# A change to a kernel

A Trainium2 kernel in raw Bass for eight cores. Each change is traced through the code before it is run; then its result is given, and at the end why.

## The inputs

From the reference program:

~~~python
D_MODEL = 1024
BATCH = 8
SEQ = 4096
DEPTH = 2
D_CONV = D_MODEL
CONV_WIDTH = 3
RET_HEADS = 4
RET_QK_DIM = 128
RET_V_DIM = 256
RET_QK = RET_HEADS * RET_QK_DIM
RET_V = RET_HEADS * RET_V_DIM
CHUNK = 128
ROPE_BASE = 10000.0
D_FF = 4 * D_MODEL
EPS = 1e-6
MAX_START = 1024
IN_SIZES = (D_CONV, D_CONV, D_CONV, RET_QK, RET_QK, RET_V, RET_V, D_MODEL, D_MODEL)
D_IN = 3 * D_CONV + 2 * RET_QK + 2 * RET_V + 2 * D_MODEL
def setup_inputs(seed: int = 0) -> dict:
    key = jax.random.key(seed)
    ks = jax.random.split(key, 14)
    f32 = jnp.float32
    def dense(k, fan_in, fan_out):
        return jax.random.normal(k, (DEPTH, fan_in, fan_out), f32) * (fan_in ** -0.5)
    def gain(k, shape):
        return 1.0 + 0.02 * jax.random.normal(k, shape, f32)
    x = jax.random.normal(ks[0], (BATCH, SEQ, D_MODEL), f32)
    start = jax.random.randint(ks[1], (BATCH, 1), 0, MAX_START, dtype=jnp.int32)
    positions = (start + jnp.arange(SEQ, dtype=jnp.int32)[None, :]).astype(jnp.int32)
    return {
        "x": x,
        "positions": positions,
        "norm_mix": gain(ks[2], (DEPTH, D_MODEL)),
        "w_in": dense(ks[3], D_MODEL, D_IN),
        "conv_w": jax.random.normal(ks[4], (DEPTH, CONV_WIDTH, D_CONV), f32) * (CONV_WIDTH ** -0.5),
        "w_conv_out": dense(ks[5], D_CONV, D_MODEL),
        "ret_norm": gain(ks[6], (DEPTH, RET_V)),
        "w_ret_out": dense(ks[7], RET_V, D_MODEL),
        "w_o": dense(ks[8], D_MODEL, D_MODEL),
        "norm_mlp": gain(ks[9], (DEPTH, D_MODEL)),
        "w_up": dense(ks[10], D_MODEL, D_FF),
        "w_down": dense(ks[11], D_FF, D_MODEL),
        "norm_final": gain(ks[12], (D_MODEL,)),
    }
~~~

## The kernel

This version passes the check below. Parts that the changes do not touch are left out, as marked.

~~~python
import numpy as np
from collections import deque
from contextlib import ExitStack
import concourse.bass as bass
import concourse.mybir as mybir
from concourse.bass_utils import run_bass_kernel_spmd
F32 = mybir.dt.float32
BF16 = mybir.dt.bfloat16
I32 = mybir.dt.int32
AF = mybir.ActivationFunctionType
ALU = mybir.AluOpType
PI = float(np.pi)
P = 128
T = 1024
TH = 512
G = 4
NCH = 8
D = 1024
L = 2
H = 4
EPS = 1e-6
NB = 7
NBLK = 38
O_CB, O_CC, O_CU, O_Q, O_K, O_V, O_G, O_GA, O_GB = 0, 1024, 2048, 3072, 3584, 4096, 5120, 6144, 7168
C_ID = 0
C_MASK = 128
C_DQ = 640
C_DK = 644
C_INVF = 648
C_MH = 712
NCONST = 716
GC = [float((1.0 - 2.0 ** (-5.0 - h)) ** 128.0) for h in range(4)]
PL = 48
P_NF = L * PL
NPAR = P_NF + 1024
B_CONV, B_PROJ, B_E, B_WO, B_MLP = 0, 6, 12, 20, 22
CONV = ("cc", "cu", "cb")
PROJ = ("q", "k", "v0", "v1", "g0", "g1")
MERGE = ("ga", "gb", "yc", "yr")
def layer_blocks():
# ... lines 41 to 46 left out
    for q in range(2):
        blocks += [("w_in", 0, O_GA + q * 512), ("w_in", 0, O_GB + q * 512),
                   ("w_conv_out", 0, q * 512), ("w_ret_out", 0, q * 512)]
    for cb in range(2):
        blocks.append(("w_o", 0, cb * 512))
    for hf in range(2):
        for j in range(4):
            blocks.append(("w_up", 0, (hf * 4 + j) * 512))
        for cb in range(2):
            for kg in range(2):
                blocks.append(("w_down", (hf * 16 + kg * 8) * 128, cb * 512))
    assert len(blocks) == NBLK
    return blocks
class Count:
    def __init__(self, sem):
        self.sem = sem
        self.n = 0
        self.at = {}
    def mark(self, event, by=1):
        self.n += by
        self.at[event] = self.n
class Banks:
    def __init__(self):
        self.order = deque(range(8))
        self.turns = [0] * 8
        self.at = {}
    def take(self, group):
        b = self.order.popleft()
        t = self.turns[b]
        self.turns[b] += 1
        self.at[group] = (b, t)
        self.order.append(b)
        return b, t
def beside_conv(p, l, c, part):
    s = []
    if p == 0:
        if part == "cb":
            if c == 0:
                s = [("presq", p, 1, 0), ("pre", p, 1, 0), ("presq", p, 1, 1), ("pre", p, 1, 1)]
            elif c < 3:
                s = [("tr", p, 1, c - 1), ("presq", p, 1, c + 1), ("pre", p, 1, c + 1)]
            else:
                s = [("tr", p, 1, 2), ("tr", p, 1, 3)]
    elif l == 0:
        if (c, part) == (0, "cc"):
            s = [("presq", p, 1, 2)]
        elif (c, part) == (0, "cb"):
            s = [("tr", p, 1, 1), ("pre", p, 1, 2)]
        elif (c, part) == (1, "cb"):
            s = [("tr", p, 1, 2)]
        elif (c, part) == (2, "cc"):
            s = [("presq", p, 1, 3)]
        elif (c, part) == (2, "cu"):
            s = [("pre", p, 1, 3)]
        elif (c, part) == (3, "cc"):
            s = [("tr", p, 1, 3)]
    elif (c, part) == (0, "cu"):
        s = [("tr", p, 1, 3)]
    return s
def pass_steps(it, l, ntiles):
    p = it * L + l
    last = p + 1 == ntiles * L
    s = []
    if p == 0:
        s += [("ldx", 0, a, g) for a in range(2) for g in range(G)]
        for g in range(G):
            s += [("presq", 0, 0, g), ("pre", 0, 0, g), ("tr", 0, 0, g)]
        s.append(("trig", 0))
    for q in range(2):
        for a in range(2):
            for c in range(4 * q, 4 * q + 4):
                for part in ("cc", "cu", "cb"):
                    s.append((part, p, a, c))
                    if (q, a) == (0, 0):
                        s += beside_conv(p, l, c, part)
    s.append(("st0", p))
    for n in range(NCH):
        s.append(("q", p, n))
        if n > 0:
            s.append(("S", p, n - 1))
        s += [("rot", p, n), ("k", p, n), ("v0", p, n), ("v1", p, n)]
        if n > 1:
            s.append(("E", p, n - 2))
        if n > 0:
            s += [("D", p, n - 1), ("O", p, n - 1), ("N", p, n - 1)]
        s.append(("g0", p, n))
        s.append(("T", p, n))
        if n > 0:
            s += [("M", p, n - 1), ("gate", p, n - 1)]
# ... lines 136 to 183 left out
def build(ntiles=4):
    S_TOK = ntiles * T
    nc = bass.Bass("TRN2", target_bir_lowering=False)
    x_d = nc.dram_tensor("x", [S_TOK, D], F32, kind="ExternalInput").ap()
    pos_d = nc.dram_tensor("pos", [P, S_TOK // P], I32, kind="ExternalInput").ap()
    cst_d = nc.dram_tensor("cst", [P, NCONST], F32, kind="ExternalInput").ap()
    par_d = nc.dram_tensor("par", [P, NPAR], F32, kind="ExternalInput").ap()
    wd = {
        "w_in": nc.dram_tensor("w_in", [L, D, 8192], F32, kind="ExternalInput").ap(),
        "w_conv_out": nc.dram_tensor("w_conv_out", [L, D, D], F32, kind="ExternalInput").ap(),
        "w_ret_out": nc.dram_tensor("w_ret_out", [L, D, D], F32, kind="ExternalInput").ap(),
        "w_o": nc.dram_tensor("w_o", [L, D, D], F32, kind="ExternalInput").ap(),
        "w_up": nc.dram_tensor("w_up", [L, D, 4096], F32, kind="ExternalInput").ap(),
        "w_down": nc.dram_tensor("w_down", [L, 4096, D], F32, kind="ExternalInput").ap(),
    }
    out_d = nc.dram_tensor("out", [S_TOK, D], F32, kind="ExternalOutput").ap()
    wbf_d = nc.dram_tensor("wbf", [L * NBLK * P, 4096], BF16).ap()
    LB = layer_blocks()
    NBF = L * NBLK
    NSTREAM = ntiles * L * NBLK
    steps = [s for it in range(ntiles) for l in range(L) for s in pass_steps(it, l, ntiles)]
    with ExitStack() as st:
        def sb(name, shape, dt):
            return st.enter_context(nc.sbuf_tensor("sb_" + name, shape, dt))
        def sem(name):
            return st.enter_context(nc.semaphore(name))
        cst = sb("cst", [P, NCONST], F32)
        par = sb("par", [P, NPAR], F32)
        ident = sb("ident", [P, P], BF16)
        x_sb = [sb("x%d" % a, [P, G, D], F32) for a in range(2)]
# ... lines 214 to 222 left out
        fin = [uni[:, g * 2048:(g + 1) * 2048].bitcast(F32) for g in range(G)]
# ... lines 224 to 243 left out
        rstd = sb("rstd", [P, 2, G], F32)
        ssq2 = sb("ssq2", [P, 2, G], F32)
        rstd2 = sb("rstd2", [P, 2, G], F32)
        ps = [st.enter_context(nc.psum_tensor("bk%d" % i, [P, 512], F32)) for i in range(8)]
# ... lines 248 to 252 left out
        bank = banks.at
        const_in = Count(sem("const_in"))
        param_in = Count(sem("param_in"))
        pos_in = Count(sem("pos_in"))
        x_in = [[Count(sem("x_in%d%d" % (a, g))) for g in range(G)] for a in range(2)]
        slot_full = [Count(sem("slot_full%d" % i)) for i in range(NB)]
        slot_cast = [Count(sem("slot_cast%d" % i)) for i in range(NB)]
        slot_kept = [Count(sem("slot_kept%d" % i)) for i in range(NB)]
        out_done = [Count(sem("out_done%d" % i)) for i in range(G)]
        setup_done = Count(sem("setup_done"))
        ssq_done = Count(sem("ssq_done"))
        ms_done = Count(sem("ms_done"))
        rstd_done = Count(sem("rstd_done"))
        xs_done = Count(sem("xs_done"))
        ssq2_done = Count(sem("ssq2_done"))
# ... lines 268 to 270 left out
        halo_in = Count(sem("halo_in"))
        halo_out = Count(sem("halo_out"))
        tap_done = Count(sem("tap_done"))
        q_scaled = Count(sem("q_scaled"))
        rot_mul = Count(sem("rot_mul"))
        rot_done = Count(sem("rot_done"))
        sig_done = Count(sem("sig_done"))
        v_part = Count(sem("v_part"))
        st_step = Count(sem("st_step"))
        stbf_done = Count(sem("stbf_done"))
        bn_step = Count(sem("bn_step"))
        gn_pow = Count(sem("gn_pow"))
        gn_done = Count(sem("gn_done"))
        nrm_done = Count(sem("nrm_done"))
        gated_done = Count(sem("gated_done"))
        merged_done = Count(sem("merged_done"))
        sqp_done = Count(sem("sqp_done"))
        sqv_done = Count(sem("sqv_done"))
        fin_act = Count(sem("fin_act"))
        fin_dve = Count(sem("fin_dve"))
        def is_cast(i):
            return i < NBF or (i < 2 * NBF and i % 2 == 1)
        def is_kept(i):
            return is_cast(i) and i // NBF == i % 2
        def evac(group):
            b, t = bank[group]
            return bank_free[b], t + 1
        def made(group):
            b, t = bank[group]
            return bank_full[b], t + 1
        def landed(i):
            k = slot_cast[i % NB] if i in slot_cast[i % NB].at else slot_full[i % NB]
            return k.sem, k.at[i]
        last_use = {}
        tm_read = [None, None]
        up_order = [(a, blk * 4 + j) for a, blk in ((0, 0), (0, 1), (1, 0), (1, 1), (0, 2), (0, 3), (1, 2), (1, 3))
                    for j in range(4)]
        up_place = {aj: r for r, aj in enumerate(up_order)}
        conv_place = {(a, c): c // 4 * 8 + a * 4 + c % 4 for a in range(2) for c in range(8)}
        conv_order = {i: ac for ac, i in conv_place.items()}
        def tensor_program():
            pe = nc.tensor
            fresh = set()
            def weights(i, group):
                if i not in fresh:
                    fresh.add(i)
                    pe.wait_ge(*landed(i))
                last_use[i] = group
                return wring[i % NB]
            def by_feature(group, w, quarter, src, first=None, second=None):
                b, t = banks.take(group)
                if t:
                    pe.wait_ge(bank_free[b], t)
                for kc in range(8):
                    if kc == 0 and first is not None:
                        pe.wait_ge(*first)
                    if kc == 4 and second is not None:
                        pe.wait_ge(*second)
                    ins = pe.matmul(ps[b][:, :], lhsT=w[:, kc * 512 + quarter * P: kc * 512 + (quarter + 1) * P],
                                    rhs=src[:, kc, :], start=(kc == 0), stop=(kc == 7))
                ins.then_inc(bank_full[b], 1)
            def by_token(group, ws, src, g):
                b, t = banks.take(group)
                if t:
                    pe.wait_ge(bank_free[b], t)
                n = 8 * len(ws)
                for i in range(n):
                    ins = pe.matmul(ps[b][:, :], lhsT=src[:, i, g * P:(g + 1) * P],
                                    rhs=ws[i // 8][:, (i % 8) * 512:(i % 8 + 1) * 512], start=(i == 0), stop=(i == n - 1))
                ins.then_inc(bank_full[b], 1)
            def to_features(group, src, half):
                b, t = banks.take(group)
                if t:
                    pe.wait_ge(bank_free[b], t)
                tp = ps[b][:].bitcast(BF16)
                for j in range(4):
                    c = half * 4 + j
                    ins = pe.transpose(out=tp[:, j * P:(j + 1) * P], in_=src[:, c * P:(c + 1) * P], identity=ident[:])
                ins.then_inc(bank_full[b], 1)
            for s in steps:
                kind = s[0]
                if kind in ("tr", "tr2"):
                    p, a, g = s[1:]
                    if s == ("tr", 0, 0, 0):
                        pe.wait_ge(setup_done.sem, setup_done.at["ident"])
                    pe.wait_ge(xs_done.sem, xs_done.at[("raw" if kind == "tr2" else "pre", p, a, g)])
                    for half in range(2):
                        to_features((kind, p, a, g, half), tm[g % 2], half)
                    tm_read[g % 2] = (kind, p, a, g, 1)
                elif kind in CONV:
                    p, a, c = s[1:]
                    w = weights(p * NBLK + B_CONV + c // 4 * 3 + CONV.index(kind), s)
                    if c == 0 and kind == "cc":
                        by_feature(s, w, c % 4, hT[a], evac(("tr", p, a, 3, 0)), evac(("tr", p, a, 3, 1)))
                    else:
                        by_feature(s, w, c % 4, hT[a])
                elif kind in PROJ:
                    p, n = s[1:]
                    w = weights(p * NBLK + B_PROJ + PROJ.index(kind), s)
                    by_token(s, [w], hT[n // G], n % G)
                elif kind == "T":
                    p, n = s[1:]
                    b, t = banks.take(s)
                    if t:
                        pe.wait_ge(bank_free[b], t)
                    pe.wait_ge(rot_done.sem, rot_done.at[("k", p, n)])
                    tp = ps[b][:].bitcast(BF16)
                    for h in range(H):
# ... lines 379 to 461 left out
        def scalar_program():
            act = nc.scalar
            for s in steps:
                kind = s[0]
                if kind == "trig":
                    it = s[1]
                    yield
                    act.wait_ge(ang_step.sem, ang_step.at[(it, "clamped")])
                    if it > 0:
                        act.wait_ge(*evac(("k", it * L - 1, NCH - 1)))
                    act.activation(out=sinb[:].rearrange("p g i -> p (g i)"), in_=scr[3][:], func=AF.Sin).then_inc(trig_done.sem, 1)
                    trig_done.mark((it, "sin"))
                    act.activation(out=cosb[:].rearrange("p g i -> p (g i)"), in_=scr[4][:], func=AF.Sin).then_inc(trig_done.sem, 1)
                    trig_done.mark((it, "cos"))
                elif kind in ("presq", "finsq"):
                    t_, a, g = s[1:]
                    if kind == "presq" and t_ % L == 0:
                        act.wait_ge(x_in[a][g].sem, x_in[a][g].at[t_ // L])
                    else:
                        pp = t_ * L + L - 1 if kind == "finsq" else t_ - 1
                        act.wait_ge(*evac(("down", pp, 1, a, g, 1)))
                    if ssq_done.n:
                        act.wait_ge(ssq_done.sem, ssq_done.n)
                    if ssq2_done.n:
                        act.wait_ge(ssq2_done.sem, ssq2_done.n)
                    act.activation(out=junk[:], in_=x_sb[a][:, g, :], func=AF.Square, accum_out=ssq[:, a, g:g + 1]).then_inc(
                        ssq_done.sem, 1)
                    ssq_done.mark(s)
                elif kind == "pre":
                    t_, a, g = s[1:]
                    act.wait_ge(rstd_done.sem, rstd_done.at[("presq", t_, a, g)])
                    if tm_read[g % 2] is not None:
                        act.wait_ge(*made(tm_read[g % 2]))
                    act.activation(out=tm[g % 2][:], in_=x_sb[a][:, g, :], func=AF.Copy, scale=rstd[:, a, g:g + 1]).then_inc(
                        xs_done.sem, 1)
                    xs_done.mark(s)
                elif kind == "final":
                    it, a, g = s[1:]
                    act.wait_ge(rstd_done.sem, rstd_done.at[("finsq", it, a, g)])
                    if out_done[g].n:
                        act.wait_ge(out_done[g].sem, out_done[g].n)
                    act.activation(out=fin[g], in_=x_sb[a][:, g, :], func=AF.Copy, scale=rstd[:, a, g:g + 1]).then_inc(
                        fin_act.sem, 1)
                    fin_act.mark(s)
                elif kind == "raw":
                    p, a, g = s[1:]
                    act.wait_ge(*evac(("wo", p, a, g, 1)))
                    act.wait_ge(*made(tm_read[g % 2]))
                    act.activation(out=tm[g % 2][:], in_=x_sb[a][:, g, :], func=AF.Copy).then_inc(xs_done.sem, 1)
                    xs_done.mark(s)
                elif kind == "sq2":
                    p, a, g = s[1:]
                    act.wait_ge(ssq_done.sem, ssq_done.n)
                    if ssq2_done.n:
                        act.wait_ge(ssq2_done.sem, ssq2_done.n)
                    act.activation(out=junk[:], in_=x_sb[a][:, g, :], func=AF.Square, accum_out=ssq2[:, a, g:g + 1]).then_inc(
                        ssq2_done.sem, 1)
                    ssq2_done.mark((p, a, g))
                elif kind == "cc":
                    p, a, c = s[1:]
                    i = conv_place[(a, c)]
                    b, t = bank[s]
                    act.wait_ge(bank_full[b], t + 1)
                    if i >= 2:
                        act.wait_ge(*evac(("cu", p) + conv_order[i - 2]))
                    elif p == 0:
                        act.wait_ge(trig_done.sem, trig_done.at[(0, "cos")])
                    act.activation(out=scr[i % 2][:], in_=ps[b][:, :], func=AF.Copy).then_inc(bank_free[b], 1)
                elif kind == "q":
                    p, n = s[1:]
                    b, t = bank[s]
                    act.wait_ge(bank_full[b], t + 1)
                    if rot_mul.n:
                        act.wait_ge(rot_mul.sem, rot_mul.n)
                    for h in range(H):
                        ins = act.activation(out=q32[:, h * P:(h + 1) * P], in_=ps[b][:, h * P:(h + 1) * P], func=AF.Copy,
                                             scale=cst[:, C_DQ + h:C_DQ + h + 1])
                        if h < H - 1:
# ... lines 540 to 558 left out
                elif kind in ("g0", "g1"):
# ... lines 560 to 563 left out
                    if n > 0:
                        act.wait_ge(*evac((kind, p, n - 1)))
                    act.activation(out=scr[i][:], in_=ps[b][:, :], func=AF.Sigmoid).then_inc(sig_done.sem, 1)
                    sig_done.mark(s)
                elif kind == "T":
                    p, n = s[1:]
                    b, t = bank[s]
                    act.wait_ge(bank_full[b], t + 1)
                    act.activation(out=qkT[n % 2], in_=ps[b][:].bitcast(BF16)[:, 0:1024], func=AF.Copy).then_inc(bank_free[b], 1)
                elif kind == "st0":
                    p = s[1]
# ... lines 575 to 579 left out
                    else:
                        act.wait_ge(setup_done.sem, setup_done.at["states"])
                    act.activation(out=stbf[0][:], in_=st32[p % L][:].rearrange("p h v -> p (h v)"), func=AF.Copy).then_inc(
                        stbf_done.sem, 1)
                    stbf_done.mark((p, 0))
                elif kind == "D":
                    p, n = s[1:]
                    if n < NCH - 1:
# ... lines 588 to 591 left out
                        act.activation(out=stbf[(n + 1) % 2][:], in_=st32[p % L][:].rearrange("p h v -> p (h v)"),
                                       func=AF.Copy).then_inc(stbf_done.sem, 1)
                        stbf_done.mark((p, n + 1))
                elif kind == "M":
# ... lines 596 to 608 left out
                elif kind in ("ga", "gb"):
# ... lines 610 to 615 left out
                    elif n == 2:
                        act.wait_ge(*evac(("g0" if kind == "ga" else "g1", p, NCH - 1)))
                    else:
                        act.wait_ge(rot_done.sem, rot_done.at[("rot" if n == 0 else "k", p, NCH - 1)])
                    i = 2 * (n % 3) + (kind == "gb")
                    act.activation(out=scr[i][:], in_=ps[b][:, :], func=AF.Sigmoid).then_inc(bank_free[b], 1)
                elif kind == "up":
                    p, hf, a, j = s[1:]
# ... lines 624 to 629 left out
                    elif r == 0 and hf == 1 and (p // L + 1, "cos") in trig_done.at and p % L == L - 1:
                        act.wait_ge(trig_done.sem, trig_done.at[(p // L + 1, "cos")])
                    act.activation(out=scr[r % 6][:], in_=ps[b][:, :], func=AF.Relu).then_inc(bank_free[b], 1)
                yield
        def vector_program():
# ... lines 635 to 648 left out
            for s in steps:
                kind = s[0]
                if kind == "trig":
# ... lines 652 to 659 left out
                    dve.tensor_tensor(out=angf[:].rearrange("p (g i) -> p g i", g=NCH),
                                      in0=posf[:, it * NCH:(it + 1) * NCH].unsqueeze(2).to_broadcast([P, NCH, 64]),
                                      in1=cst[:, C_INVF:C_INVF + 64].unsqueeze(1).to_broadcast([P, NCH, 64]),
                                      op=ALU.mult).then_inc(ang_step.sem, 1)
                    ang_step.mark((it, "angle"))
                    dve.wait_ge(ang_step.sem, ang_step.at[(it, "angle")])
                    dve.tensor_scalar(out=angk, in0=angf[:], scalar1=1.0 / (2 * PI), scalar2=None, op0=ALU.mult).then_inc(ang_step.sem, 1)
                    ang_step.mark((it, "turns"))
                    dve.wait_ge(ang_step.sem, ang_step.at[(it, "turns")])
                    dve.tensor_copy(out=angm[:], in_=angk).then_inc(ang_step.sem, 1)
                    ang_step.mark((it, "float"))
                    dve.wait_ge(ang_step.sem, ang_step.at[(it, "float")])
                    dve.scalar_tensor_tensor(out=sin_a[:], in0=angm[:], scalar=-2 * PI, in1=angf[:], op0=ALU.mult, op1=ALU.add).then_inc(
                        ang_step.sem, 1)
                    ang_step.mark((it, "rest"))
                    dve.wait_ge(ang_step.sem, ang_step.at[(it, "rest")])
                    dve.tensor_scalar(out=angm[:], in0=sin_a[:], scalar1=PI, scalar2=-2 * PI, op0=ALU.is_gt, op1=ALU.mult).then_inc(
                        ang_step.sem, 1)
                    ang_step.mark((it, "over"))
                    dve.wait_ge(ang_step.sem, ang_step.at[(it, "over")])
                    dve.tensor_tensor(out=sin_a[:], in0=sin_a[:], in1=angm[:], op=ALU.add).then_inc(ang_step.sem, 1)
                    ang_step.mark((it, "sin"))
                    dve.wait_ge(ang_step.sem, ang_step.at[(it, "sin")])
                    dve.tensor_scalar(out=cos_a[:], in0=sin_a[:], scalar1=0.5 * PI, scalar2=None, op0=ALU.add).then_inc(
                        ang_step.sem, 1)
                    ang_step.mark((it, "shifted"))
                    dve.wait_ge(ang_step.sem, ang_step.at[(it, "shifted")])
                    dve.tensor_scalar(out=angm[:], in0=cos_a[:], scalar1=PI, scalar2=-2 * PI, op0=ALU.is_gt, op1=ALU.mult).then_inc(
                        ang_step.sem, 1)
                    ang_step.mark((it, "over2"))
                    dve.wait_ge(ang_step.sem, ang_step.at[(it, "over2")])
                    dve.tensor_tensor(out=cos_a[:], in0=cos_a[:], in1=angm[:], op=ALU.add).then_inc(ang_step.sem, 1)
                    ang_step.mark((it, "cos"))
                    dve.wait_ge(ang_step.sem, ang_step.at[(it, "cos")])
                    dve.tensor_scalar(out=sin_a[:], in0=sin_a[:], scalar1=-PI, scalar2=PI, op0=ALU.max, op1=ALU.min).then_inc(ang_step.sem, 1)
                    ang_step.mark((it, "sin_clamped"))
                    dve.tensor_scalar(out=cos_a[:], in0=cos_a[:], scalar1=-PI, scalar2=PI, op0=ALU.max, op1=ALU.min).then_inc(ang_step.sem, 1)
                    ang_step.mark((it, "clamped"))
                elif kind == "final":
                    g = s[3]
                    dve.wait_ge(fin_act.sem, fin_act.at[s])
                    dve.tensor_tensor(out=fin[g], in0=fin[g], in1=par[:, P_NF:P_NF + D], op=ALU.mult).then_inc(fin_dve.sem, 1)
                    fin_dve.mark(s)
                elif kind in ("tr", "tr2", "E"):
                    if kind == "E":
                        p, n = s[1:]
                        a, g = divmod(n, G)
                        gain, dst, group = p % L * PL + 8, hid[a][:, 8:16, :], ("E", p, n)
                    else:
                        p, a, g = s[1:]
                        gain, dst, group = p % L * PL + (0 if kind == "tr" else 16), hT[a], s
                    for half in range(2):
                        b, t = bank[group + (half,)]
                        dve.wait_ge(bank_full[b], t + 1)
                        dve.tensor_tensor(
                            out=dst[:, half * 4:half * 4 + 4, g * P:(g + 1) * P],
                            in0=ps[b][:].bitcast(BF16)[:, 0:512].rearrange("p (j t) -> p j t", j=4),
                            in1=par[:, gain + half * 4:gain + half * 4 + 4].unsqueeze(2).to_broadcast([P, 4, P]),
                            op=ALU.mult).then_inc(bank_free[b], 1)
                elif kind == "cu":
                    p, a, c = s[1:]
                    i = conv_place[(a, c)]
# ... lines 722 to 724 left out
                    w = p % L * PL + 24 + c * 3
                    b, t = bank[s]
                    dve.wait_ge(bank_full[b], t + 1)
                    dve.wait_ge(*evac(("cc", p, a, c)))
                    if n >= 2:
                        dve.wait_ge(halo_out.sem, n - 1)
                    dve.tensor_tensor(out=z[:, 2:TH + 2], in0=ps[b][:, :], in1=scr[i % 2][:], op=ALU.mult).then_inc(bank_free[b], 1)
                    dve.wait_ge(bank_free[b], t + 1)
                    if i >= 2:
                        dve.wait_ge(*evac(("cb", p) + conv_order[i - 2]))
                    dve.tensor_scalar(out=acc[:], in0=z[:, 2:TH + 2], scalar1=par[:, w + 2:w + 3], scalar2=None, op0=ALU.mult).then_inc(
                        tap_done.sem, 1)
                    tap_done.mark((n, 2))
                    dve.wait_ge(tap_done.sem, tap_done.at[(n, 2)])
                    dve.wait_ge(halo_in.sem, n + 1)
                    dve.scalar_tensor_tensor(out=acc[:], in0=z[:, 1:TH + 1], scalar=par[:, w + 1:w + 2], in1=acc[:],
                                             op0=ALU.mult, op1=ALU.add).then_inc(tap_done.sem, 1)
                    tap_done.mark((n, 1))
                    dve.wait_ge(tap_done.sem, tap_done.at[(n, 1)])
                    dve.scalar_tensor_tensor(out=acc[:], in0=z[:, 0:TH], scalar=par[:, w:w + 1], in1=acc[:],
                                             op0=ALU.mult, op1=ALU.add).then_inc(tap_done.sem, 1)
                    tap_done.mark((n, 0))
                elif kind == "cb":
# ... lines 748 to 751 left out
                    dve.wait_ge(tap_done.sem, tap_done.at[(p * 16 + i, 0)])
                    dve.tensor_tensor(out=hid[a][:, c, :], in0=ps[b][:, :], in1=scr[2 + i % 2][:], op=ALU.mult).then_inc(bank_free[b], 1)
                elif kind in ("rot", "k"):
                    p, n = s[1:]
                    if kind == "rot":
                        i, src = 0, q32
                        dve.wait_ge(*evac(("q", p, n)))
                        if n == 0:
                            dve.wait_ge(*evac(("cb", p, 1, 7)))
                            dve.wait_ge(trig_done.sem, trig_done.at[(p // L, "cos")])
                    else:
# ... lines 763 to 782 left out
                elif kind in ("g0", "g1"):
# ... lines 784 to 792 left out
                    dve.tensor_tensor(out=gg_bf[n % 2][:, gb * 512:(gb + 1) * 512], in0=ps[b][:, :], in1=scr[4 + gb][:],
                                      op=ALU.mult).then_inc(bank_free[b], 1)
                elif kind == "S":
                    p, n = s[1:]
                    b, t = bank[s]
                    dve.wait_ge(bank_full[b], t + 1)
                    dve.tensor_tensor(out=sT[n % 2][:], in0=ps[b][:, :], in1=maskT, op=ALU.mult).then_inc(bank_free[b], 1)
                elif kind == "D":
                    p, n = s[1:]
# ... lines 802 to 814 left out
                elif kind == "N":
# ... lines 816 to 822 left out
                    if nrm_done.n >= 2 * 2:
                        dve.wait_ge(*evac(("O", p, n - 2, 1) if n >= 2 else ("O", p - 1, NCH - 2 + n, 1)))
                    for h in range(H):
                        dve.wait_ge(bn_step.sem, bn_step.at[(p, n, "stats", h)])
# ... lines 827 to 830 left out
                    bn_step.mark((p, n, "var"))
                    dve.tensor_scalar(out=gn_b[k2][:], in0=mv[:, :, 0], scalar1=-1.0, scalar2=None, op0=ALU.mult).then_inc(bn_step.sem, 1)
                    bn_step.mark((p, n, "mean"))
                elif kind in ("yc", "yr"):
# ... lines 835 to 837 left out
                    dve.wait_ge(bank_full[b], t + 1)
                    dve.wait_ge(*evac(("ga" if kind == "yc" else "gb", p, a, c)))
                    dve.tensor_tensor(out=scr[i][:], in0=ps[b][:, :], in1=scr[i][:], op=ALU.mult).then_inc(bank_free[b], 1)
                elif kind == "wo":
                    p, a, g, cb = s[1:]
# ... lines 843 to 846 left out
                elif kind == "up":
                    p, hf, a, j = s[1:]
                    r = up_place[(a, j)]
                    if r % 2 == 1:
                        dve.wait_ge(*evac(s))
                        dve.tensor_tensor(out=hid[a][:, j, :], in0=scr[r % 6][:], in1=scr[r % 6][:], op=ALU.mult).then_inc(
                            sqv_done.sem, 1)
                        sqv_done.mark((p, hf, a, j))
                elif kind == "down":
                    p, hf, a, g, cb = s[1:]
                    b, t = bank[s]
                    xa = x_sb[a][:, g, cb * 512:(cb + 1) * 512]
                    dve.wait_ge(bank_full[b], t + 1)
                    if hf == 0 and cb == 0 and g == 0:
                        dve.wait_ge(ssq2_done.sem, ssq2_done.at[(p, a, G - 1)])
                        dve.tensor_scalar(out=rstd2[:, a, :], in0=ssq2[:, a, :], scalar1=1.0 / D, scalar2=EPS, op0=ALU.mult,
                                          op1=ALU.add).then_inc(rstd2_done.sem, 1)
                        rstd2_done.mark((p, a, "ms"))
# ... lines 865 to 868 left out
                    if hf == 1:
                        dve.wait_ge(*evac(("down", p, 0, a, g, cb)))
                    dve.scalar_tensor_tensor(out=xa, in0=ps[b][:, :], scalar=rstd2[:, a, g:g + 1], in1=xa,
                                             op0=ALU.mult, op1=ALU.add).then_inc(bank_free[b], 1)
                yield
        def gpsimd_program():
            pool = nc.gpsimd
            def load_cast(i):
                slot = slot_cast[i % NB]
                kept = slot_kept[i % NB]
                if i >= NB:
                    pool.wait_ge(*made(last_use[i - NB]))
                    pool.wait_ge(*landed(i - NB))
                    if is_kept(i - NB):
                        pool.wait_ge(kept.sem, kept.at[i - NB])
                l, j = divmod(i % NBF, NBLK)
                name, row0, col0 = LB[j]
                pool.dma_start(out=wring[i % NB][:].rearrange("p (kc c) -> p kc c", kc=8),
                               in_=wd[name][l, row0:row0 + 8 * P, col0:col0 + 512].rearrange("(kc p) c -> p kc c", p=P)).then_inc(
                    slot.sem, 16)
                slot.mark(i, 16)
            for i in range(NB):
                load_cast(i)
            yield
            for m, s in enumerate(steps):
                kind = s[0]
                for i in released.get(m, ()):
                    if is_cast(i + NB):
                        load_cast(i + NB)
                if kind in ("presq", "finsq"):
                    a, g = s[2:]
                    pool.wait_ge(ssq_done.sem, ssq_done.at[s])
                    pool.tensor_scalar(out=rstd[:, a, g:g + 1], in0=ssq[:, a, g:g + 1], scalar1=1.0 / D, scalar2=EPS,
                                       op0=ALU.mult, op1=ALU.add).then_inc(ms_done.sem, 1)
                    ms_done.mark(s)
                    pool.wait_ge(ms_done.sem, ms_done.at[s])
                    pool.tensor_tensor(out=rstd[:, a, g:g + 1], in0=rstd[:, a, g:g + 1], in1=mhalf, op=ALU.pow).then_inc(
                        rstd_done.sem, 1)
                    rstd_done.mark(s)
                elif kind == "cu":
                    p, a, c = s[1:]
                    i = conv_place[(a, c)]
# ... lines 911 to 920 left out
                    pool.tensor_copy(out=z[:, 0:2], in_=halo[:, p % L, c, :]).then_inc(halo_in.sem, 1)
                    pool.wait_ge(*evac(("cu", p, a, c)))
                    pool.wait_ge(halo_in.sem, n + 1)
                    pool.tensor_copy(out=halo[:, p % L, c, :], in_=z[:, TH:TH + 2]).then_inc(halo_out.sem, 1)
# ... lines 925 to 944 left out
                elif kind == "N":
# ... lines 946 to 951 left out
                    pool.wait_ge(gn_pow.sem, gn_pow.at[(p, n)])
                    pool.tensor_tensor(out=gn_b[n % 2][:], in0=gn_b[n % 2][:], in1=gn_r[n % 2][:], op=ALU.mult).then_inc(gn_done.sem, 1)
                    gn_done.mark((p, n))
                elif kind == "gate":
# ... lines 956 to 960 left out
                    if tm_read[n % 2] is not None:
                        pool.wait_ge(*made(tm_read[n % 2]))
                    pool.tensor_tensor(out=tm[n % 2][:], in0=on32[:], in1=gg_bf[n % 2], op=ALU.mult).then_inc(gated_done.sem, 1)
                    gated_done.mark((p, n))
                elif kind == "yr":
# ... lines 966 to 971 left out
                elif kind == "up":
                    p, hf, a, j = s[1:]
                    r = up_place[(a, j)]
                    if r % 2 == 0:
                        pool.wait_ge(*evac(s))
                        pool.tensor_tensor(out=hid[a][:, j, :], in0=scr[r % 6][:], in1=scr[r % 6][:], op=ALU.mult).then_inc(
                            sqp_done.sem, 1)
                        sqp_done.mark((p, hf, a, j))
                yield
        def sync_program():
            sp = nc.sync
            def load(i):
                slot = slot_full[i % NB]
                sid = i % NBF
                first = sid + sid % 2 * NBF
                kept = slot_kept[first % NB]
                sp.wait_ge(kept.sem, kept.at[first])
                sp.wait_ge(*made(last_use[i - NB]))
                sp.wait_ge(*landed(i - NB))
                if i - NB in slot_kept[i % NB].at:
                    sp.wait_ge(slot_kept[i % NB].sem, slot_kept[i % NB].at[i - NB])
                sp.dma_start(out=wring[i % NB][:], in_=wbf_d[sid * P:(sid + 1) * P, :]).then_inc(slot.sem, 16)
                slot.mark(i, 16)
            def keep(i):
                kept = slot_kept[i % NB]
                sp.wait_ge(*landed(i))
                if kept.n:
                    sp.wait_ge(kept.sem, kept.n)
                sid = i % NBF
                sp.dma_start(out=wbf_d[sid * P:(sid + 1) * P, :], in_=wring[i % NB][:]).then_inc(kept.sem, 16)
                kept.mark(i, 16)
            sp.dma_start(out=cst[:], in_=cst_d).then_inc(const_in.sem, 16)
            const_in.mark(0, 16)
            sp.dma_start(out=posi[:], in_=pos_d).then_inc(pos_in.sem, 16)
            pos_in.mark(0, 16)
            sp.dma_start(out=par[:], in_=par_d).then_inc(param_in.sem, 16)
            param_in.mark(0, 16)
            yield
            for m, s in enumerate(steps):
                kind = s[0]
                if kind == "ldx":
                    it, a, g = s[1:]
                    if it > 0:
                        sp.wait_ge(fin_act.sem, fin_act.at[("final", it - 1, a, g)])
                    r0 = it * T + (a * G + g) * P
                    sp.dma_start(out=x_sb[a][:, g, :], in_=x_d[r0:r0 + P, :]).then_inc(x_in[a][g].sem, 16)
                    x_in[a][g].mark(it, 16)
                    if s == ("ldx", 0, 1, G - 1):
                        for i in range(0, NB, 2):
                            keep(i)
                elif kind == "final":
                    it, a, g = s[1:]
                    r0 = it * T + (a * G + g) * P
                    sp.wait_ge(fin_dve.sem, fin_dve.at[s])
                    sp.dma_start(out=out_d[r0:r0 + P, :], in_=fin[g]).then_inc(out_done[g].sem, 16)
                    out_done[g].mark(s, 16)
                for i in released.get(m, ()):
                    if is_kept(i + NB):
                        keep(i + NB)
                    elif i + NB < NSTREAM and not is_cast(i + NB):
                        load(i + NB)
                yield
            for done in out_done + slot_kept + slot_cast + slot_full:
                if done.n:
                    sp.wait_ge(done.sem, done.n)
        released = {}
        for m, s in enumerate(steps):
            if s[0] in CONV and s[2] == 1 and s[3] % 4 == 3:
                released[m] = [s[1] * NBLK + B_CONV + s[3] // 4 * 3 + CONV.index(s[0])]
            elif s[0] in PROJ and s[2] == NCH - 1:
                released[m] = [s[1] * NBLK + B_PROJ + PROJ.index(s[0])]
            elif s[0] in MERGE and s[2] == 1 and s[3] % 4 == 3:
                released[m] = [s[1] * NBLK + B_E + s[3] // 4 * 4 + MERGE.index(s[0])]
            elif s[0] == "wo" and s[2:4] == (1, G - 1):
                released[m] = [s[1] * NBLK + B_WO + s[4]]
            elif s[0] == "up" and s[3] == 1 and s[4] % 4 == 3:
                released[m] = [s[1] * NBLK + B_MLP + s[2] * 8 + s[4] // 4]
            elif s[0] == "down" and s[3:5] == (1, G - 1):
                i = s[1] * NBLK + B_MLP + s[2] * 8 + 4 + s[5] * 2
                released[m] = [i, i + 1]
# ... lines 1052 to 1080 left out
def make_params(norm_mix, conv_w, ret_norm, norm_mlp, norm_final):
    p = np.zeros((P, NPAR), np.float32)
    for l in range(L):
        o = l * PL
        p[:, o + 0:o + 8] = np.asarray(norm_mix[l]).reshape(8, P).T
        p[:, o + 8:o + 16] = np.asarray(ret_norm[l]).reshape(8, P).T
        p[:, o + 16:o + 24] = np.asarray(norm_mlp[l]).reshape(8, P).T
        p[:, o + 24:o + 48] = np.asarray(conv_w[l]).reshape(3, 8, P).transpose(2, 1, 0).reshape(P, 24)
    p[:, P_NF:P_NF + D] = np.asarray(norm_final)[None, :]
    return p
_NC_CACHE = {}
def kernel(x, positions, norm_mix, w_in, conv_w, w_conv_out, ret_norm, w_ret_out, w_o, norm_mlp, w_up, w_down, norm_final):
    x = np.asarray(x, np.float32)
    B, S_, _ = x.shape
# ... lines 1095 to 1100 left out
    par = make_params(norm_mix, conv_w, ret_norm, norm_mlp, norm_final)
# ... lines 1102 to 1117 left out
~~~

## The check

Each version is built for the chip and then run in the instruction-level simulator with its race detector on. The run must end, and the outputs must be finite and agree with the reference within bounds. A version can fail by a data race, a semaphore race, a deadlock, NaN or inf, wrong values, a read of memory that it has not written, or a refusal by the build. The simulator fills memory that was never written with NaN and refuses most reads of bytes that still belong to an earlier tile.

## Change 1, to the kernel above

~~~diff
--- before.py
+++ after.py
@@ -114,6 +114,8 @@
         s.append(("trig", 0))
     for q in range(2):
         for a in range(2):
+            if p == 0 and (q, a) == (0, 0):
+                s += [("ahead", part, 0, 0, c) for part in ("cc", "cu") for c in range(4)]
             for c in range(4 * q, 4 * q + 4):
                 for part in ("cc", "cu", "cb"):
                     s.append((part, p, a, c))
@@ -286,8 +288,7 @@
         merged_done = Count(sem("merged_done"))
         sqp_done = Count(sem("sqp_done"))
         sqv_done = Count(sem("sqv_done"))
-        fin_act = Count(sem("fin_act"))
-        fin_dve = Count(sem("fin_dve"))
+        fin_done = Count(sem("fin_done"))
         def is_cast(i):
             return i < NBF or (i < 2 * NBF and i % 2 == 1)
         def is_kept(i):
@@ -357,7 +358,12 @@
                     for half in range(2):
                         to_features((kind, p, a, g, half), tm[g % 2], half)
                     tm_read[g % 2] = (kind, p, a, g, 1)
-                elif kind in CONV:
+                elif kind in CONV and s in bank:
+                    pass
+                elif kind in CONV or kind == "ahead":
+                    if kind == "ahead":
+                        s = s[1:]
+                        kind = s[0]
                     p, a, c = s[1:]
                     w = weights(p * NBLK + B_CONV + c // 4 * 3 + CONV.index(kind), s)
                     if c == 0 and kind == "cc":
@@ -495,14 +501,6 @@
                     act.activation(out=tm[g % 2][:], in_=x_sb[a][:, g, :], func=AF.Copy, scale=rstd[:, a, g:g + 1]).then_inc(
                         xs_done.sem, 1)
                     xs_done.mark(s)
-                elif kind == "final":
-                    it, a, g = s[1:]
-                    act.wait_ge(rstd_done.sem, rstd_done.at[("finsq", it, a, g)])
-                    if out_done[g].n:
-                        act.wait_ge(out_done[g].sem, out_done[g].n)
-                    act.activation(out=fin[g], in_=x_sb[a][:, g, :], func=AF.Copy, scale=rstd[:, a, g:g + 1]).then_inc(
-                        fin_act.sem, 1)
-                    fin_act.mark(s)
                 elif kind == "raw":
                     p, a, g = s[1:]
                     act.wait_ge(*evac(("wo", p, a, g, 1)))
@@ -696,10 +694,13 @@
                     dve.tensor_scalar(out=cos_a[:], in0=cos_a[:], scalar1=-PI, scalar2=PI, op0=ALU.max, op1=ALU.min).then_inc(ang_step.sem, 1)
                     ang_step.mark((it, "clamped"))
                 elif kind == "final":
-                    g = s[3]
-                    dve.wait_ge(fin_act.sem, fin_act.at[s])
-                    dve.tensor_tensor(out=fin[g], in0=fin[g], in1=par[:, P_NF:P_NF + D], op=ALU.mult).then_inc(fin_dve.sem, 1)
-                    fin_dve.mark(s)
+                    it, a, g = s[1:]
+                    dve.wait_ge(rstd_done.sem, rstd_done.at[("finsq", it, a, g)])
+                    if out_done[g].n:
+                        dve.wait_ge(out_done[g].sem, out_done[g].n)
+                    dve.scalar_tensor_tensor(out=fin[g], in0=x_sb[a][:, g, :], scalar=rstd[:, a, g:g + 1],
+                                             in1=par[:, P_NF:P_NF + D], op0=ALU.mult, op1=ALU.mult).then_inc(fin_done.sem, 1)
+                    fin_done.mark(s)
                 elif kind in ("tr", "tr2", "E"):
                     if kind == "E":
                         p, n = s[1:]
@@ -887,9 +888,13 @@
                                in_=wd[name][l, row0:row0 + 8 * P, col0:col0 + 512].rearrange("(kc p) c -> p kc c", p=P)).then_inc(
                     slot.sem, 16)
                 slot.mark(i, 16)
-            for i in range(NB):
+            load_cast(0)
+            yield
+            for i in range(1, NB):
+                if i == 1:
+                    for g in range(G):
+                        pool.wait_ge(x_in[0][g].sem, 16)
                 load_cast(i)
-            yield
             for m, s in enumerate(steps):
                 kind = s[0]
                 for i in released.get(m, ()):
@@ -1012,7 +1017,9 @@
                 if kind == "ldx":
                     it, a, g = s[1:]
                     if it > 0:
-                        sp.wait_ge(fin_act.sem, fin_act.at[("final", it - 1, a, g)])
+                        sp.wait_ge(fin_done.sem, fin_done.at[("final", it - 1, a, g)])
+                    elif a == 1 and g == 0:
+                        sp.wait_ge(*landed(2))
                     r0 = it * T + (a * G + g) * P
                     sp.dma_start(out=x_sb[a][:, g, :], in_=x_d[r0:r0 + P, :]).then_inc(x_in[a][g].sem, 16)
                     x_in[a][g].mark(it, 16)
@@ -1022,7 +1029,7 @@
                 elif kind == "final":
                     it, a, g = s[1:]
                     r0 = it * T + (a * G + g) * P
-                    sp.wait_ge(fin_dve.sem, fin_dve.at[s])
+                    sp.wait_ge(fin_done.sem, fin_done.at[s])
                     sp.dma_start(out=out_d[r0:r0 + P, :], in_=fin[g]).then_inc(out_done[g].sem, 16)
                     out_done[g].mark(s, 16)
                 for i in released.get(m, ()):
~~~

### Trace

1. The hunks in diff order.
 - `pass_steps`: for p = 0, before the first conv loop, eight `("ahead", part, 0, 0, c)` steps. They move PSUM bank turns.
 - Semaphores: `fin_act` and `fin_dve` become `fin_done`.
 - `tensor_program`: an `ahead` step issues the `cc` or `cu` matmuls; the later step is skipped when `s in bank`.
 - `scalar_program`: the `final` branch is removed.
 - `vector_program`: `final` becomes one `scalar_tensor_tensor` on `x_sb`, `rstd`, `par`, `fin`.
 - `gpsimd_program`: only `load_cast(0)` precedes the yield; loads 1 to 6 follow four waits on `x_in[0][g]`.
 - `sync_program`: `ldx` waits use `fin_done`; the first `ldx` of a = 1 waits on `landed(2)`. The store waits on `fin_done`.

2. Names in the `ahead` steps. The step `("ahead", "cc", 0, 0, c)` becomes `("cc", 0, 0, c)` by `s = s[1:]`, which is the key that ACT later uses in `bank[s]`. CONV indices give weights i = 0 for `cc` and i = 1 for `cu`, the same as before. In the printed lines the other engines have no branch for `ahead`, and `released` is keyed on the real `cc`/`cu` steps. The comprehension's `part` and `c` are local to it. The naming is consistent.

3. Operands of the eight groups. Does hT[0] exist when they run? The first is c = 0, `cc`, so it keeps `evac(("tr", p, a, 3, 0))` before kc = 0 and `evac(("tr", p, a, 3, 1))` before kc = 4. The DVE writes hT tiles in g order, and those increments come on completion of the g = 3 evacuations; the remaining groups follow on the same PE queue, where the Trainium skill's page on TensorE says matmuls start and complete in program order. The inputs are covered.

4. Bank turns. `Banks.take` is a round robin. For p = 0 the steps before conv that take banks are `tr` for g = 0..3, two halves each:
 - tr(0,0): banks 0, 1; tr(0,1): 2, 3; tr(0,2): 4, 5; tr(0,3): 6, 7, all turn 0.
 - ahead cc 0, 1, 2, 3: banks 0, 1, 2, 3, turn 1.
 - ahead cu 0, 1, 2, 3: banks 4, 5, 6, 7, turn 1.
 All eight banks are now held. Each needs `bank_free[b] >= 1` from the DVE `tr` evacuations, which depends on nothing later. These eight issue.

5. The next takes by PE follow step order. `cc` 0 and `cu` 0 are skipped. `cb` 0 takes bank 0, turn 2, and waits `bank_free[0] >= 2`, the second increment being ACT's evacuation of cc 0. ACT's `cc` 0 has i = 0 and waits `trig_done` "cos"; nothing there depends on `cb`. Bank 0 is released.

6. After cb 0, `beside_conv` gives `presq`, `pre` for (1,0) and (1,1), no `tr`. ACT's `pre` (1,0) waits on `made(tm_read[0])`, which is tr(0,2) half 1, already made. `pre` (1,1) waits tr(0,3), also made. Their data need the `ldx` of a = 1, held by `landed(2)`; the pool's load of slot 2 waits only for the four a = 0 loads, which sync issues earlier. ACT therefore reaches `cc` 1 (bank 1, turn 1) and frees bank 1 to 2. PE's `cb` 1 takes bank 1, turn 2, and proceeds.

7. After cb 1, `beside_conv` gives, for c = 1, `[("tr", p, 1, 0), ("presq", p, 1, 2), ("pre", p, 1, 2)]`. PE's tr(1,0) takes bank 2 for half 0 and bank 3 for half 1, both turn 2. Half 0 runs `pe.wait_ge(bank_free[b], t)` with t = 2. Which increment supplies the second count of bank 2? The first was DVE's tr(0,1) half 0. The second is ACT's `cc` 2: `act.activation(out=scr[i % 2][:], in_=ps[b][:, :], ...).then_inc(bank_free[b], 1)`. Bank 3's second count is ACT's `cc` 3.

8. Where does `cc` 2 stand on ACT? ACT walks the same step list, so its order is cc 1, presq(1,2), pre(1,2), cc 2. Does pre(1,2) wait on tr(1,0)? It has g = 2, so it writes `tm[0]`, whose last reader is tr(1,0), set by `tm_read[g % 2] = (kind, p, a, g, 1)`. ACT emits `act.wait_ge(*made(tm_read[g % 2]))`, that is `bank_full[3] >= 3`, raised by tr(1,0) half 1.

9. The recorded `tm_read[0]` depends on the order in which the generators are advanced; that driver is left out. The printed bodies yield once per step, and `made` looks up `bank[group]`, so a matching round is implied. Between tr(1,0) and pre(1,2) lies `presq`, and a lag of one step either way does not bring another `tr` with even g (tr(1,1) comes only after cb 2) or lose this one. The wait is also what protects `tm[0]`, filled by pre(1,0).

10. The cycle closes. PE stands at tr(1,0) half 0 until `bank_free[2]` reaches 2. ACT, a strict FIFO with its own instruction stream, stands at pre(1,2) until `bank_full[3]` reaches 3, and cc 2 is behind it. `bank_full[3]` has reached only 2 (tr(0,1) half 1, ahead cc 3). DVE could not help: it touches bank 2 next at its own tr(1,0), which waits for PE. Before the change, cb 1 preceded tr(1,0) and cc 2 followed it on PE, so tr(1,0) never needed cc 2's evacuation. The `ahead` groups introduced the backward dependency.

11. Could another order of banks avoid it? `cb` 0 and `cb` 1 are the only takes between the eight `ahead` groups and tr(1,0), since `presq` and `pre` take none. The bank numbers are fixed at build, so the wait is met on every schedule.

12. The remaining hunks, briefly. DVE `final` reads `x_sb`, `rstd` (a `[P, 1]` fp32 scalar) and `par`, all SBUF, legal for `scalar_tensor_tensor`. It waits on `rstd_done`, itself downstream of ACT's `finsq` read, and keeps the `out_done[g]` wait before overwriting `fin[g]`. The reload of `x_sb` now waits for `fin_done`, whose increment follows the DVE read; the store waits on the same count. No old name remains in the printed lines.

13. Pool start-up: the four `x_in` waits precede load 1; sync issues those loads before it waits on `landed(2)`, and `slot_cast[2].at[2]` is recorded in the pool's second round, before sync reaches `ldx` (0, 1, 0). There is no second cycle.

14. Weighing: the only fault found is the wait of PE on ACT's cc 2 and of ACT's pre(1,2) on PE's tr(1,0). It is certain on every schedule and arises in the first pass, before any output is written. The forecast is a deadlock.

Verdict before the run: it deadlocks (chance of passing: 3 in 100).

### Result

The version deadlocked.

~~~text
DeadlockException: Deadlock detected!
simulate(): machine quiescent with 5 timeline(s) still parked — deadlock:
  Core 0: ACT waits for PE, PE waits for ACT.
  Core 0: ACT is stuck at I-375 (EventSemaphore, just before kernel.py:501): bank_full3 (Sem103) is 2 and must be >= 3. PE I-362 (Matmult, kernel.py:349) would add 1, but comes 9 instructions after I-353, where PE is stuck; 365 more instructions would add to it.
  Core 0: PE is stuck at I-353 (EventSemaphore, just before kernel.py:349): bank_free2 (Sem110) is 1 and must be >= 2. ACT I-379 (Activation, kernel.py:527) would add 1, but comes 4 instructions after I-375, where ACT is stuck; 366 more instructions would add to it.
  Core 0: PL is stuck at I-394 (EventSemaphore, just before kernel.py:929): bank_free6 (Sem114) is 1 and must be >= 2. ACT I-829 (Activation, kernel.py:527) would add 1, but comes 34 instructions after I-375, where ACT is stuck; 366 more instructions would add to it.
  Core 0: DVE is stuck at I-363 (EventSemaphore, just before kernel.py:715): bank_full2 (Sem102) is 2 and must be >= 3. PE I-357 (Matmult, kernel.py:349) would add 1, but comes 4 instructions after I-353, where PE is stuck; 365 more instructions would add to it.
  Core 0: SP is stuck at I-697 (EventSemaphore, just before kernel.py:1006): slot_cast1 (Sem135) is 16 and must be >= 32. PL I-690 (DMACopy, kernel.py:887) would add 16, but comes 36 instructions after I-394, where PL is stuck; 14 more instructions would add to it.
~~~

## Trying a fix

Steps 7 to 10 found it. PE I-353 is tr(1,0), short of `bank_free2` 2 from ACT I-379, `cc` 2; ACT I-375 is pre(1,2), short of `bank_full3` 3 from PE I-362. Both copies must follow `cc` 3 on ACT, since bank 3 needs it too.

~~~diff
--- before.py
+++ after.py
@@ -85,7 +85,9 @@
                 s = [("presq", p, 1, 0), ("pre", p, 1, 0), ("presq", p, 1, 1), ("pre", p, 1, 1)]
             elif c < 3:
-                s = [("tr", p, 1, c - 1), ("presq", p, 1, c + 1), ("pre", p, 1, c + 1)]
+                s = [("tr", p, 1, c - 1), ("presq", p, 1, c + 1)]
             else:
                 s = [("tr", p, 1, 2), ("tr", p, 1, 3)]
+        elif (c, part) == (3, "cc"):
+            s = [("pre", p, 1, 2), ("pre", p, 1, 3)]
     elif l == 0:
         if (c, part) == (0, "cc"):
~~~

ACT now frees banks 2 and 3 before pre(1,2). Its `cc` 3 needs only DVE's `cu` 1, which precedes DVE's tr(1,0). Then tr(1,1) needs `cu` 1 and `cu` 2, both free of pre(1,2), so pre(1,3) can follow. All eight ahead groups stay. Bank turns are unchanged, and tr(1,2) still follows both copies. The remaining risk is a fault hidden behind the deadlock, perhaps in the moved `final` or a left-out wait. Chance of passing: 85 in 100.

The patched version passed the check.

The run confirms that the cycle is gone and that no second fault stood behind it in the simulator; the patched version was not run on a chip. The patch cures the fault and keeps all eight ahead groups. ACT now runs pre(1,2) and pre(1,3) after `cc` 3, where the kernel before the change ran them before `cc` 2 and `cc` 3. The forecast's "needs only DVE's `cu` 1" is false: `cc` 3 also waits with `act.wait_ge(bank_full[b], t + 1)` for PE's ahead group, which PE issues before tr(1,0), so the patch does not suffer from it. The argument for the patch also rests on lines left out of DVE's `cu` and `cb` branches and of Pool's `cu` branch, and on the left-out driver; that they close no new cycle is known from the passing run alone.

## Why change 1 failed

The rule comes from code and message: a wait cannot precede, on its own queue, what feeds it, directly or through the wait of another engine. The `tm_read` wait also stands in the kernel before the change. There tr(1,0) fell on banks 6 and 7, which only needed tr(0,3) evacuated. A chip would be harmed too: the Trainium skill's page on hangs names an unsatisfiable set of semaphore waits as a cause (chip not run).

The trace in hindsight. Step 9's "The printed bodies yield once per step" is false. The `trig` branch of `scalar_program` has a `yield` of its own besides the one that ends each step. It did no harm, because step 9 allows for a lag of one step. Steps 7, 8 and 10 and step 9's conclusion that pre(1,2) waits for tr(1,0) decided the case, and they hold.

Step 9, and step 13's order of `slot_cast[2].at[2]` before `ldx`, rested on the left-out code that advances the generators. The failing run settles step 9: ACT did wait for tr(1,0). On step 13, SP was parked behind the parked PL, so the start-up waits were not the block. Step 12's `final` was not reached in that run; the patched version leaves it alone and passed.

To carry over. When matmul groups are hoisted over a round-robin bank allocator, recount which bank each later taker receives, and check that the evacuation it waits for does not sit, on its engine's queue, behind a wait for that same taker or for anything queued behind it.
